# A change to a kernel

A Trainium2 kernel in Tile for eight cores. Each change is traced through the code before it is run; then its result is given, and at the end why.

## The inputs

From the reference program:

~~~python
D_MODEL = 1024
BATCH = 1
SEQ = 1024
DEPTH = 1
CHUNK = 64
N_META = 16
EPS = 1e-6
NEG = -1e30
ML_HEADS = 4
ML_DQK = 128
ML_DV = 256
ML_CONV = 4
GATE_CAP = 15.0
RT_HEADS = 4
RT_DQK = 128
RT_DV = 256
ROPE_BASE = 10000.0
D_MIX = ML_HEADS * ML_DV + RT_HEADS * RT_DV
COLUMN_SIZES = (
    ML_HEADS * ML_DQK,
    ML_HEADS * ML_DQK,
    ML_HEADS * ML_DV,
    ML_HEADS * ML_DV,
    ML_HEADS,
    ML_HEADS,
    RT_HEADS * RT_DQK,
    RT_HEADS * RT_DQK,
    RT_HEADS * RT_DV,
    RT_HEADS * RT_DV,
)
D_IN = sum(COLUMN_SIZES)
D_FF = 2816
FFN_CONV = 3
kernel_name = "hymba_mlstm_retention_convffn"
_drawn_inputs = setup_float32
def setup_float32(seed: int = 0) -> dict:
    key = jax.random.key(0)
    ks = jax.random.split(key, 20)
    f32 = jnp.float32
    nrm = lambda k, s, sc: jax.random.normal(k, s, f32) * sc
    return {
        "x": nrm(ks[0], (BATCH, SEQ, D_MODEL), 1.0),
        "meta_tokens": nrm(ks[1], (N_META, D_MODEL), 1.0),
        "norm_mix_g": 1.0 + nrm(ks[2], (DEPTH, D_MODEL), 0.02),
        "w_in": nrm(ks[3], (DEPTH, D_MODEL, D_IN), D_MODEL ** -0.5),
        "ml_conv_w": nrm(ks[4], (DEPTH, ML_CONV, 2 * ML_HEADS * ML_DQK), ML_CONV ** -0.5),
        "ml_b_i": nrm(ks[5], (DEPTH, ML_HEADS), 0.1),
        "ml_b_f": jnp.linspace(3.0, 6.0, ML_HEADS, dtype=f32)[None, :] + nrm(ks[6], (DEPTH, ML_HEADS), 0.1),
        "ml_norm_g": 1.0 + nrm(ks[7], (DEPTH, ML_HEADS * ML_DV), 0.02),
        "rt_norm_g": 1.0 + nrm(ks[8], (DEPTH, RT_HEADS * RT_DV), 0.02),
        "w_out": nrm(ks[9], (DEPTH, D_MIX, D_MODEL), D_MIX ** -0.5),
        "norm_ffn_g": 1.0 + nrm(ks[10], (DEPTH, D_MODEL), 0.02),
        "w_up": nrm(ks[11], (DEPTH, D_MODEL, D_FF), D_MODEL ** -0.5),
        "w_gate": nrm(ks[12], (DEPTH, D_MODEL, D_FF), D_MODEL ** -0.5),
        "ffn_conv_w": nrm(ks[13], (DEPTH, FFN_CONV, D_FF), FFN_CONV ** -0.5),
        "w_down": nrm(ks[14], (DEPTH, D_FF, D_MODEL), D_FF ** -0.5),
        "norm_final_g": 1.0 + nrm(ks[15], (D_MODEL,), 0.02),
    }
def setup_float32(seed=0):
    import zlib
    import numpy as np
    out = dict(_drawn_inputs(seed))
    spreads = {}
    factors = {'ml_b_i': 64.0,
     'ml_norm_g': 81.505,
     'rt_norm_g': 77.357,
     'norm_ffn_g': 12.533,
     'norm_final_g': 23.495}
    for name, (base, spread) in spreads.items():
        noise = np.random.default_rng([zlib.crc32(name.encode()), seed]).standard_normal(out[name].shape)
        drawn = base * np.exp(spread * noise) if base else spread * noise
        out[name] = __import__('jax').numpy.asarray(drawn.astype(out[name].dtype))
    for name, factor in factors.items():
        out[name] = (out[name] * factor).astype(out[name].dtype)
    return out
def setup_inputs():
    return {k: jnp.asarray(v).astype(jnp.bfloat16) for k, v in setup_float32(0).items()}
~~~

## The kernel

This version passes the check below. Parts that the changes do not touch are left out, as marked.

~~~python
import numpy as np
import ml_dtypes
import concourse.bass as bass
import concourse.tile as tile
from concourse import mybir
BF = mybir.dt.bfloat16
F32 = mybir.dt.float32
ACT = mybir.ActivationFunctionType
OP = mybir.AluOpType
AX = mybir.AxisListType
ALL = ("core_a", "core_b", "hbm")
GROUPS = [list(range(8))]
NEG = -1e30
EPS = 1e-6
T = 1040
def input_shard_spec():
    return {
        "w_up": (None, None, ALL),
        "w_gate": (None, None, ALL),
        "ffn_conv_w": (None, None, ALL),
    }
PC = {}
def _percore():
    cols = [("oh", 8), ("c15f", 9), ("addli", 9), ("ftab", 9), ("lgtab", 9), ("f", 1), ("f1", 1),
            ("fh", 1), ("f1h", 1), ("fe", 1), ("d3", 8)]
    n = 0
    for k, w in cols:
        PC[k] = (n, n + w)
        n += w
    tab = np.zeros((8, 128, n), np.float32)
    valid = np.ones((128, 9), np.float32)
    valid[16:, 0] = 0.0
    for c in range(8):
        f = 1.0 if c < 4 else 0.0
        h = c % 4
        def put(k, v):
            a, b = PC[k]
            tab[c, :, a:b] = v
        oh = np.zeros(8)
        oh[h] = 1
        oh[4 + h] = 1
        put("oh", oh)
        put("c15f", 15.0 * f * valid)
        put("addli", np.where(valid > 0, 0.0, NEG))
        put("ftab", f * valid)
        lg = np.log1p(-np.exp2(-(5.0 + h)))
        put("lgtab", (1 - f) * lg * valid)
        put("f", f)
        put("f1", 1 - f)
        put("fh", 0.5 * f)
        put("f1h", 0.5 * (1 - f))
        put("fe", f * 1e-3)
        d3 = np.zeros(8)
        d3[3] = d3[7] = 1 - f
        put("d3", d3)
    return tab
def _rope():
    d = 128
    inv = (10000.0 ** (-np.arange(0, d, 2, dtype=np.float64) / d))
    pos = np.arange(T) + 48.0
    ang = pos[None, :] * inv[:, None]
    tab = np.zeros((2, 128, 2, T), np.float32)
    tab[0, :, 0, :] = 0.5
    tab[1, :, 0, :] = np.concatenate([np.cos(ang)] * 2, 0)
    tab[1, :, 1, :] = np.concatenate([np.sin(ang)] * 2, 0)
    return tab.astype(ml_dtypes.bfloat16)
def _cbf():
    ident = np.eye(128)
    P = np.zeros((128, 128))
    for m in range(64):
# ... lines 71 to 73 left out
    E = np.zeros((128, 9, 128))
# ... lines 75 to 79 left out
def _cf32():
    tri = (np.arange(128)[:, None] <= np.arange(128)[None, :]).astype(np.float32)
    return np.concatenate([tri, np.eye(128), np.ones((128, 128))], 1).astype(np.float32)
def kernel(tc, ins, outs):
    nc = tc.nc
    out = outs[0]
    V, S, G, PE, SY = nc.vector, nc.scalar, nc.gpsimd, nc.tensor, nc.sync
    MM = PE.matmul
    pctab = _percore()
    d_pc = nc.inline_tensor(pctab, name="c_pc")
    d_rope = nc.inline_tensor(_rope(), name="c_rope")
    d_cb = nc.inline_tensor(_cbf(), name="c_bf")
    d_cf = nc.inline_tensor(_cf32(), name="c_f32")
    NPC = pctab.shape[2]
    pid = nc.partition_id()
# ... lines 95 to 97 left out
    offvo = head * 256 + isrt * 3080
# ... lines 99 to 101 left out
    with contextlib.ExitStack() as es:
        cp = es.enter_context(tc.sbuf_pool(name="const", bufs=1))
        ep_cm = tc.sbuf_pool(name="early", bufs=1)
        ep = ep_cm.__enter__()
        wk_cm = tc.sbuf_pool(name="worke", bufs=2)
        wk = wk_cm.__enter__()
        pst = es.enter_context(tc.psum_pool(name="pst", bufs=1))
        pmm = es.enter_context(tc.psum_pool(name="pmm", bufs=3))
        pgp = es.enter_context(tc.psum_pool(name="pgp", bufs=1))
        pat = es.enter_context(tc.psum_pool(name="pat", bufs=3))
        misc = pgp.tile([128, 512], F32, name="misc")
        mpos = [0]
        def mcol(n):
            a = mpos[0]
            mpos[0] += n
            assert mpos[0] <= 512
            return misc[:, a:a + n]
        def ptp(shape, dt=BF):
            return pst.tile(shape, dt, name="tp", tag="tp")
        def pab(shape):
            return pat.tile(shape, BF, name="atb", tag="at")
        def pm(shape):
            return pmm.tile(shape, F32, name="mm", tag="mm")
        def pa(shape):
            return pat.tile(shape, F32, name="at", tag="at")
        xm = ep.tile([16, 1024], BF, name="xm")
        xb = [ep.tile([128, 1024], BF, name=f"xb{i}") for i in range(8)]
        wvo = ep.tile([128, 8, 512], BF, name="wvo")
        wqk = ep.tile([128, 8, 256], BF, name="wqk")
        wg = ep.tile([128, 8, 8], BF, name="wg")
        g1 = cp.tile([128, 8], BF, name="g1")
        cb = cp.tile([128, 1664], BF, name="cb")
        cf = cp.tile([128, 384], F32, name="cf")
        pc = cp.tile([128, NPC], F32, name="pc")
        rope = ep.tile([128, 2, T], BF, name="rope")
        vecs = cp.tile([64, 128], BF, name="vecs")
        b8 = cp.tile([128, 8], BF, name="b8")
        V.memset(vecs[:], 0.0)
        wr = w_in[0].rearrange("(k p) n -> p k n", p=128)
        SY.dma_start(out=xb[0][:], in_=x[0, 0:128, :])
        SY.dma_start(out=cb[:], in_=d_cb[:, :])
        SY.dma_start(out=xb[1][:], in_=x[0, 128:256, :])
        SY.dma_start(out=xm[:], in_=ins["meta_tokens"][:, :])
        S.dma_start(out=wvo[:, :, 0:256], in_=wr[:, :, bass.ds(offvo + 1024, 256)])
        SY.dma_start(out=g1[:], in_=ins["norm_mix_g"][0].rearrange("(k p) -> p k", p=128))
        SY.dma_start(out=xb[2][:], in_=x[0, 256:384, :])
        SY.dma_start(out=wg[:], in_=wr[:, :, 3072:3080])
        SY.dma_start(out=xb[3][:], in_=x[0, 384:512, :])
        S.dma_start(out=wvo[:, :, 256:512], in_=wr[:, :, bass.ds(offvo + 2048, 256)])
        SY.dma_start(out=pc[:], in_=d_pc[bass.ds(pid, 1), :, :].rearrange("a p n -> (a p) n"))
        for i in range(4, 8):
            SY.dma_start(out=xb[i][:], in_=x[0, i * 128:(i + 1) * 128, :])
        cw = ins["ml_conv_w"]
        fcw = ins["ffn_conv_w"]
        G.dma_start(out=b8[:, 0:4], in_=ins["ml_b_i"][0:1, :].broadcast_to([128, 4]))
        G.dma_start(out=b8[:, 4:8], in_=ins["ml_b_f"][0:1, :].broadcast_to([128, 4]))
        SY.dma_start(out=vecs[0:4, :], in_=cw[0][:, bass.ds(head * 128, 128)])
        SY.dma_start(out=vecs[4:8, :], in_=cw[0][:, bass.ds(head * 128 + 512, 128)])
        SY.dma_start(out=cf[:], in_=d_cf[:, :])
        SY.dma_start(out=wqk[:, :, 0:128], in_=wr[:, :, bass.ds(offqk, 128)])
        SY.dma_start(out=wqk[:, :, 128:256], in_=wr[:, :, bass.ds(offqk + 512, 128)])
        SY.dma_start(out=vecs[16:24, :], in_=ins["norm_ffn_g"][0].rearrange("(k p) -> k p", p=128))
        SY.dma_start(out=vecs[24:32, :], in_=ins["norm_final_g"][:].rearrange("(k p) -> k p", p=128))
        SY.dma_start(out=vecs[32:34, :], in_=ins["ml_norm_g"][0][bass.ds(head * 256, 256)].rearrange("(k p) -> k p", p=128))
        SY.dma_start(out=vecs[34:36, :], in_=ins["rt_norm_g"][0][bass.ds(head * 256, 256)].rearrange("(k p) -> k p", p=128))
        SY.dma_start(out=vecs[36:42, :], in_=fcw[0][:, 0:256].rearrange("t (m p) -> t m p", p=128))
        SY.dma_start(out=vecs[42:45, 0:96], in_=fcw[0][:, 256:352])
        SY.dma_start(out=rope[:], in_=d_rope[bass.ds(isrt, 1), :, :, :].rearrange("a p s t -> (a p) s t"))
        own = [cp.tile([66, 1024], BF, name=f"own{i}") for i in range(2)]
        for hf in range(2):
            SY.dma_start(out=own[hf][0:64, :], in_=x[0][bass.ds(pid * 64 + hf * 512, 64), :])
        SY.dma_start(out=own[0][64:66, :], in_=ins["meta_tokens"][14:16, :])
        wo = cp.tile([128, 16, 1024], BF, name="wo")
        wor = ins["w_out"][0].rearrange("(t p) n -> p t n", p=128)
        for i in range(4):
            SY.dma_start(out=wo[:, i * 4:(i + 1) * 4, :], in_=wor[:, i * 4:(i + 1) * 4, :])
        wu = cp.tile([128, 8, 704], BF, name="wu")
        SY.dma_start(out=wu[:, :, 0:352], in_=ins["w_up"][0].rearrange("(k p) n -> p k n", p=128))
        SY.dma_start(out=wu[:, :, 352:704], in_=ins["w_gate"][0].rearrange("(k p) n -> p k n", p=128))
        wd = cp.tile([128, 8, 3, 1024], BF, name="wd")
        wdr = ins["w_down"][0].rearrange("(c f) n -> f c n", c=8)
        for t in range(3):
            r = 128 if t < 2 else 96
            SY.dma_start(out=wd[0:r, 0:4, t, :], in_=wdr[t * 128:t * 128 + r, 0:4, :])
            SY.dma_start(out=wd[0:r, 4:8, t, :], in_=wdr[t * 128:t * 128 + r, 4:8, :])
        ident = cb[:, 0:128]
        Pm = cb[:, 128:256]
        maskb = cb[:, 256:384]
        onesb = cb[:, 384:512]
        Eh = cb[:, 512:1664].rearrange("p (c n) -> p c n", c=9)
        tri = cf[:, 0:128]
        identf = cf[:, 128:256]
        onesf = cf[:, 256:384]
        def pcc(k):
            a, b = PC[k]
            return pc[:, a:b]
        nhalf = cp.tile([128, 8], F32, name="nhalf")
        V.memset(nhalf[:], -0.5)
        lowc = cp.tile([9, 128], F32, name="lowc")
        V.memset(lowc[:], -3e38)
        lne = cp.tile([128, 2], F32, name="lne")
        V.memset(lne[:, 0:1], float(np.log(1e-6)))
        V.memset(lne[:, 1:2], 1.0)
        def fold_g():
            V.tensor_tensor(wg[:], wg[:], g1[:].unsqueeze(2).broadcast_to([128, 8, 8]), OP.mult)
        def fold_vo(h):
            for k in range(8):
                V.tensor_scalar(wvo[:, k, h * 256:h * 256 + 256], wvo[:, k, h * 256:h * 256 + 256], g1[:, k:k + 1], None, OP.mult)
        def fold_qk():
            for k in range(8):
                V.tensor_scalar(wqk[:, k, :], wqk[:, k, :], g1[:, k:k + 1], None, OP.mult)
        vt = gn = dg = bsel = bi15 = None
        def params():
            nonlocal vt, gn, dg, bsel, bi15
            pv = pab([128, 64])
            PE.transpose(pv[:], vecs[:], ident[0:64, 0:64])
            vt = cp.tile([128, 64], F32, name="vt")
            V.tensor_copy(vt[:], pv[:])
            gn = cp.tile([128, 2], F32, name="gn")
            gtmp = cp.tile([128, 2], F32, name="gtmp")
            V.tensor_scalar(gtmp[:], vt[:, 34:36], pcc("f1"), None, OP.mult)
            V.scalar_tensor_tensor(gn[:], vt[:, 32:34], pcc("f"), gtmp[:], OP.mult, OP.add)
            weff = cp.tile([128, 8], F32, name="weff")
            V.scalar_tensor_tensor(weff[:], vt[:, 0:8], pcc("f"), pcc("d3"), OP.mult, OP.add)
            dg = cp.tile([128, 8, 128], BF, name="dg")
            for t in range(8):
                G.tensor_scalar(dg[:, t, :], ident, weff[:, t:t + 1], None, OP.mult)
            bs8 = cp.tile([128, 8], F32, name="bs8")
            V.tensor_tensor(bs8[:], b8[:], pcc("oh"), OP.mult)
            bsel = cp.tile([128, 2], F32, name="bsel")
            V.tensor_reduce(bsel[:], bs8[:].rearrange("p (a b) -> p a b", a=2), AX.X, OP.add)
            bi15 = cp.tile([128, 1], F32, name="bi15")
            V.tensor_scalar(bi15[:], bsel[:, 0:1], 1.0 / 15.0, None, OP.mult)
        uT = ep.tile([128, 8, T], BF, name="uT")
        vaug = ep.tile([128, 9, 258], BF, name="vaug")
        gate = ep.tile([128, 9, 256], BF, name="gate")
        qraw = ep.tile([128, T + 3], BF, name="qraw")
        kraw = ep.tile([128, T + 3], BF, name="kraw")
        qT = ep.tile([128, T], BF, name="qT")
        kT = ep.tile([128, T], BF, name="kT")
        V.memset(vaug[:, :, 256:258], 1.0)
        V.memset(qraw[:, 0:3], 0.0)
        V.memset(kraw[:, 0:3], 0.0)
        Cf = cp.tile([128, 257], F32, name="Cf")
        Cb = ep.tile([128, 8, 257], BF, name="Cb")
        def chunk_cols(c):
            return (0, 16) if c == 0 else (16 + (c - 1) * 128, 128)
        gt = cp.tile([128, 9, 8], F32, name="gt")
        V.memset(gt[:], 0.0)
        gpm = mcol(72).rearrange("p (c e) -> p c e", c=9)
        def front(c):
            c0, n = chunk_cols(c)
            xin = xm if c == 0 else xb[c - 1]
            ss = wk.tile([128, 4], F32, name="ss", bufs=4)
            xn = wk.tile([128, 1024], BF, name="xn", bufs=3)
            S.activation(xn[:n], xin[:n], ACT.Square, accum_out=ss[:n, 0:1])
            V.tensor_scalar(ss[:n, 1:2], ss[:n, 0:1], 1.0 / 1024, EPS, OP.mult, OP.add)
            G.tensor_tensor(ss[:n, 2:3], ss[:n, 1:2], nhalf[:n, 0:1], OP.pow)
            V.tensor_scalar(xn[:n], xin[:n], ss[:n, 2:3], None, OP.mult)
            tp = pab([128, 8, 128])
            for k in range(8):
                PE.transpose(tp[:, k, 0:n], xn[:n, k * 128:(k + 1) * 128], ident[0:n, 0:n])
            V.tensor_copy(uT[:, :, c0:c0 + n], tp[:, :, 0:n])
            for k in range(8):
                MM(gpm[:n, c, :], uT[:, k, c0:c0 + n], wg[:, k, :], start=(k == 0), stop=(k == 7))
        def vo(c):
            c0, n = chunk_cols(c)
            vo = pm([128, 512])
            for k in range(8):
                MM(vo[:n], uT[:, k, c0:c0 + n], wvo[:, k, :], start=(k == 0), stop=(k == 7))
            S.copy(vaug[:n, c, 0:256], vo[:n, 0:256])
            th = wk.tile([128, 256], F32, name="th")
            S.activation(th[:n], vo[:n, 256:512], ACT.Tanh, scale=0.5)
            Z = wk.tile([128, 256], F32, name="Z", bufs=1)
            V.tensor_scalar(Z[:n], vo[:n, 256:512], pcc("f1h")[:n], pcc("fh")[:n], OP.mult, OP.add)
            V.scalar_tensor_tensor(gate[:n, c, :], th[:n], 1.0, Z[:n], OP.add, OP.mult)
        def qk(c0, n):
            for wi, (raw, dst) in enumerate(((qraw, qT), (kraw, kT))):
                p = pm([128, 512])
                for k in range(8):
                    MM(p[:, 0:n], wqk[:, k, wi * 128:(wi + 1) * 128], uT[:, k, c0:c0 + n], start=(k == 0), stop=(k == 7))
                S.copy(raw[:, 3 + c0:3 + c0 + n], p[:, 0:n])
                a = pm([128, 512])
                for t in range(4):
                    MM(a[:, 0:n], dg[:, wi * 4 + t, :], raw[:, c0 + t:c0 + t + n], start=(t == 0), stop=(t == 3))
                b = pm([128, 512])
                MM(b[:, 0:n], Pm, raw[:, 3 + c0:3 + c0 + n], start=True, stop=True)
                th = wk.tile([128, 512], F32, name="thq", bufs=1)
                S.activation(th[:, 0:n], a[:, 0:n], ACT.Tanh, scale=0.5)
                X = wk.tile([128, 512], BF, name="X", bufs=1)
                V.scalar_tensor_tensor(X[:, 0:n], th[:, 0:n], pcc("fh"), rope[:, 0, c0:c0 + n], OP.mult, OP.add)
                r1 = X
                V.tensor_tensor(r1[:, 0:n], a[:, 0:n], X[:, 0:n], OP.mult)
                r2 = wk.tile([128, 512], BF, name="r2", bufs=1)
                V.tensor_tensor(r2[:, 0:n], b[:, 0:n], rope[:, 1, c0:c0 + n], OP.mult)
                V.tensor_tensor(dst[:, c0:c0 + n], r1[:, 0:n], r2[:, 0:n], OP.add)
        def gates():
            n = 9
            V.tensor_tensor(gt[:16, 0, :], gpm[:16, 0, :], pcc("oh")[:16], OP.mult)
            V.tensor_tensor(gt[:, 1:9, :], gpm[:, 1:9, :], pcc("oh")[:, None, :].broadcast_to([128, 8, 8]), OP.mult)
            sel = wk.tile([128, 9, 2], F32, name="sel", bufs=1)
            V.tensor_reduce(sel[:], gt[:].rearrange("p c (a b) -> p c a b", a=2), AX.X, OP.add)
            GB = wk.tile([128, 64], F32, name="GB", bufs=1)
            V.memset(GB[:], 0.0)
            gw = wk.tile([128, 6, 9], F32, name="gw", bufs=1)
            t1, LI, z, az, ez, LF = [gw[:, i, :] for i in range(6)]
            V.tensor_scalar(z, sel[:, :, 1], bsel[:, 1:2], None, OP.add)
            V.scalar_tensor_tensor(az, z, -1.0, z, OP.mult, OP.max)
            S.activation(ez, az, ACT.Exp, scale=-1.0)
            S.activation(az, ez, ACT.Ln, bias=lne[:, 1:2])
            S.activation(t1, sel[:, :, 0], ACT.Tanh, scale=1.0 / 15, bias=bi15[:])
            V.scalar_tensor_tensor(LF, z, 0.0, az, OP.min, OP.subtract)
            V.tensor_tensor(LF, LF, pcc("ftab"), OP.mult)
            V.tensor_tensor(LF, LF, pcc("lgtab"), OP.add)
            V.tensor_tensor(LI, t1, pcc("c15f"), OP.mult)
            V.tensor_tensor(LI, LI, pcc("addli"), OP.add)
            pB = mcol(9)
            MM(pB, tri, LF, start=True, stop=True)
            pr2 = mcol(9)
            MM(pr2[0:1], onesf[:, 0:1], LF, start=True, stop=True)
            V.tensor_copy(GB[:, 32:41], pB)
            V.tensor_tensor(GB[:, 0:9], LI, pB, OP.subtract)
            pT = mcol(128)
            PE.transpose(pT[0:64], GB[:], identf)
            M = wk.tile([9, 128], F32, name="M", bufs=1)
            V.tensor_tensor_scan(M[:], pT[0:9], lowc[:], -3e38, OP.max, OP.max)
            pr = mcol(9)
            MM(pr[0:1], M[:, 127:128], identf[0:9, 0:9], start=True, stop=True)
            mr = wk.tile([1, 64], F32, name="mr", bufs=1)
            V.memset(mr[:], 0.0)
            V.memset(mr[:, 0:1], NEG)
            prs = wk.tile([1, 32], F32, name="prs", bufs=1)
            V.tensor_copy(prs[:, 16:25], pr2[0:1])
            V.tensor_copy(prs[:, 0:9], pr[0:1])
            V.tensor_tensor_scan(mr[:, 1:10], prs[:, 0:9], prs[:, 16:25], NEG, OP.max, OP.add)
            V.tensor_tensor(mr[:, 16:25], mr[:, 0:9], prs[:, 0:9], OP.max)
            V.tensor_tensor(mr[:, 32:41], mr[:, 0:9], mr[:, 16:25], OP.subtract)
            pcol = mcol(1)
            MM(pcol[0:9], mr[:, 0:9], onesf[0:1, 0:1], start=True, stop=True)
            pbc = mcol(48)
            MM(pbc, onesf[0:1, :], mr[:, 0:48], start=True, stop=True)
            mpc = wk.tile([9, 1], F32, name="mpc", bufs=1)
            V.tensor_copy(mpc[:], pcol[0:9])
            nmu = wk.tile([9, 128], F32, name="nmu", bufs=1)
            V.tensor_scalar(nmu[:], M[:], mpc[:], -1.0, OP.max, OP.mult)
            Rs = wk.tile([128, 128], BF, name="Rs", bufs=1)
            V.memset(Rs[:], 0.0)
            V.tensor_copy(Rs[0:9, :], nmu[:])
            rr = wk.tile([9, 128], F32, name="rr", bufs=1)
            V.tensor_tensor(rr[:], nmu[:], Rs[0:9, :], OP.subtract)
            mid = wk.tile([9, 128], BF, name="mid", bufs=1)
            V.tensor_copy(mid[:], rr[:])
            V.tensor_copy(Rs[32:41, :], mid[:])
            V.tensor_tensor(Rs[64:73, :], rr[:], mid[:], OP.subtract)
            bc = wk.tile([128, 48], F32, name="bc", bufs=1)
            V.tensor_copy(bc[:], pbc)
            pmc = mcol(9)
            PE.transpose(pmc, nmu[:], identf[0:9, 0:9])
            gx = wk.tile([128, 5, 9], F32, name="gx", bufs=1)
            Gs, wc, dec, enm, mc = [gx[:, i, :] for i in range(5)]
            V.tensor_scalar(Gs, GB[:, 0:9], float(np.log(128.0 ** -0.5)), None, OP.add)
            V.tensor_tensor(wc, Gs, bc[:, 16:25], OP.subtract)
            S.activation(wc, wc, ACT.Exp)
            S.activation(dec, bc[:, 32:41], ACT.Exp)
            V.tensor_tensor(mc, pmc, GB[:, 32:41], OP.subtract)
            S.activation(enm, mc, ACT.Exp, scale=2.0, bias=lne[:, 0:1])
            return Rs, Gs, bc, enm, wc, dec
        snd = [cp.tile([128, 8, 2, 66], BF, name="sndA"), cp.tile([128, 8, 2, 64], BF, name="sndB")]
        def attn0(gs):
            Rs, Gs, bc, enm, wc, dec = gs
            D = mcol(16)[0:16]
            MM(D, Eh[:, 0, 0:16], Rs[:, 0:16], start=True, stop=False)
            MM(D, ident[:, 0:16], maskb[:, 0:16], start=False, stop=True)
            W = wk.tile([16, 16], BF, name="W0", bufs=1)
            S.activation(W[:], D, ACT.Exp, bias=Gs[0:16, 0:1])
            s = mcol(16)[0:16]
            MM(s, kT[:, 0:16], qT[:, 0:16], start=True, stop=True)
            sT = wk.tile([16, 16], BF, name="sT0", bufs=1)
            V.tensor_tensor(sT[:], s, W[:], OP.mult)
            tk = ptp([128, 8, 128])
            PE.transpose(tk[0:16, 0, :], kT[:, 0:16], ident)
            kw = wk.tile([16, 128], BF, name="kw0", bufs=1)
            V.tensor_scalar(kw[:], tk[0:16, 0, :], wc[0:16, 0:1], None, OP.mult)
            Z = pa([128, 512])
            dn = mcol(2)
            MM(Z[:, 256:512], kw[:], vaug[0:16, 0, 0:256], start=True, stop=True)
            MM(dn[:, 0:1], kw[:], vaug[0:16, 0, 256:257], start=True, stop=True)
            V.tensor_copy(Cf[:, 0:256], Z[:, 256:512])
            V.tensor_copy(Cf[:, 256:257], dn[:, 0:1])
            S.copy(Cb[:, 0, :], Cf[:])
            H = Z[0:16, 0:256]
            MM(H, sT[:], vaug[0:16, 0, 0:256], start=True, stop=True)
            MM(dn[0:16, 1:2], sT[:], vaug[0:16, 0, 256:257], start=True, stop=True)
            st = wk.tile([16, 6], F32, name="st0", bufs=1)
            V.bn_stats(st[:], H)
            mv = wk.tile([16, 2], F32, name="mv0", bufs=1)
            V.bn_aggr(mv[:], st[:])
            ad = wk.tile([16, 4], F32, name="ad0", bufs=1)
            S.activation(ad[:, 0:1], dn[0:16, 1:2], ACT.Square, scale=pcc("fe")[0:16])
            V.scalar_tensor_tensor(ad[:, 1:2], ad[:, 0:1], enm[0:16, 0:1], mv[:, 1:2], OP.max, OP.add)
            G.tensor_tensor(ad[:, 2:3], ad[:, 1:2], nhalf[0:16, 0:1], OP.pow)
            y = wk.tile([16, 256], BF, name="y0", bufs=1)
            V.tensor_scalar(y[:], H, mv[:, 0:1], ad[:, 2:3], OP.subtract, OP.mult)
            V.tensor_tensor(y[:], y[:], gate[0:16, 0, :], OP.mult)
            for t in range(2):
                PE.transpose(tk[:, 1 + t, 0:16], y[:, t * 128:(t + 1) * 128], ident[0:16, 0:16])
            for t in range(2):
                V.tensor_scalar(snd[0][:, :, t, 0:2], tk[:, 1 + t:2 + t, 14:16].broadcast_to([128, 8, 2]), gn[:, t:t + 1], None, OP.mult)
        def attn(hf, gs):
# ... lines 411 to 418 left out
            W = wk.tile([128, 4, 128], BF, name="W", bufs=1)
# ... lines 420 to 426 left out
            kw = wk.tile([128, 4, 128], BF, name="kw", bufs=1)
# ... lines 428 to 431 left out
            E = wk.tile([128, 4, 128], BF, name="E", bufs=1)
# ... lines 433 to 443 left out
            for jp in range(2):
                U = pa([128, 2, 256])
# ... lines 446 to 456 left out
            st = wk.tile([128, 4, 6], F32, name="st", bufs=1)
            mv = wk.tile([128, 4, 2], F32, name="mv", bufs=1)
            ad = wk.tile([128, 4, 4], F32, name="ad", bufs=1)
            y = wk.tile([128, 4, 256], BF, name="y", bufs=1)
            Hs = []
            for jp in range(2):
                H = pa([128, 2, 256])
# ... lines 464 to 479 left out
            for jp in range(2):
                V.tensor_scalar(y[:, jp * 2, :], Hs[jp][:, 0, :], mv[:, jp * 2, 0:1], ad[:, 2, jp * 2:jp * 2 + 1], OP.subtract, OP.mult)
                S.activation(y[:, jp * 2 + 1, :], Hs[jp][:, 1, :], ACT.Identity, bias=ad[:, 3, jp * 2 + 1:jp * 2 + 2], scale=ad[:, 2, jp * 2 + 1:jp * 2 + 2])
                V.tensor_tensor(y[:, jp * 2:jp * 2 + 2, :], y[:, jp * 2:jp * 2 + 2, :], gate[:, f + jp * 2:f + jp * 2 + 2, :], OP.mult)
                for jj in range(2):
                    j = jp * 2 + jj
                    for t in range(2):
                        PE.transpose(th[:, t, j, :], y[:, j, t * 128:(t + 1) * 128], ident)
            sd = snd[hf]
            o = 2 if hf == 0 else 0
            V.tensor_scalar(sd[:, :, 0, o:o + 64], th[:, 0].rearrange("p j (a b) -> p (j a) b", a=2), gn[:, 0:1], None, OP.mult)
            S.activation(sd[:, :, 1, o:o + 64], th[:, 1].rearrange("p j (a b) -> p (j a) b", a=2), ACT.Copy, scale=gn[:, 1:2])
        rh = [cp.tile([128, 8, 2, 66], BF, name="rhA"), cp.tile([128, 8, 2, 64], BF, name="rhB")]
        def xchg(dst, src, pat, a2a=True):
            with tc.collective(replica_groups=GROUPS, shared_outs=[dst], sems=1) as cc:
                (rv,) = cc.sems
                if a2a:
                    inc = cc.remote_dma_broadcast_einops(dst, src, remote_sem=rv, rearrange=pat)
                else:
                    inc = cc.remote_dma_broadcast_einops(dst, src, remote_sem=rv, repeat=pat)
                cc.wait_inc(rv, inc, acquire=[dst])
        halves = [[1, 2, 3, 4], [5, 6, 7, 8]]
        pieces = [[(0, 264), (264, 264)], [(528, 512)]]
        def send(hf):
            xchg(rh[hf][:].rearrange("p r t n -> p r (t n)"), snd[hf][:].rearrange("p r t n -> p r (t n)"), "R p S f -> S p R f")
        for c in (1, 0, 2):
            front(c)
            if c == 1:
                fold_g()
        fold_vo(0)
        fold_vo(1)
        vo(1)
        vo(0)
        front(3)
        front(4)
        vo(2)
        vo(3)
        for c in (5, 6, 7, 8):
            front(c)
        params()
        gs = gates()
        vo(4)
        fold_qk()
        for (c0, n) in pieces[0]:
            qk(c0, n)
        attn0(gs)
        attn(0, gs)
        send(0)
        for c in halves[1]:
            vo(c)
        for (c0, n) in pieces[1]:
            qk(c0, n)
        attn(1, gs)
        send(1)
        wk_cm.__exit__(None, None, None)
        ep_cm.__exit__(None, None, None)
        lp = es.enter_context(tc.sbuf_pool(name="late", bufs=1, reuse_waits="tile"))
        h1 = [lp.tile([128, 8, 66], F32, name="h1A"), lp.tile([128, 8, 64], F32, name="h1B")]
        us = [lp.tile([128, 8, 64], BF, name=f"us{i}") for i in range(2)]
        uh = lp.tile([128, 8, 2], BF, name="uh")
        sqt = [lp.tile([128, 8, 66], BF, name=f"sq{i}") for i in range(2)]
        hgt = [lp.tile([128, 8, 66], F32, name=f"hg{i}") for i in range(2)]
        sml = [lp.tile([66, 72], F32, name=f"sml{i}") for i in range(2)]
        ua = [lp.tile([128, 8, 8, 64], BF, name=f"ua{i}") for i in range(2)]
        upS = lp.tile([128, 3, 2 + 1024], BF, name="upS")
        asd = [lp.tile([128, 8, 3, 64], BF, name=f"asd{i}") for i in range(2)]
        ard = [lp.tile([128, 8, 3, 64], BF, name=f"ard{i}") for i in range(2)]
        wk = es.enter_context(tc.sbuf_pool(name="workl", bufs=2, reuse_waits="tile"))
        def rstd_col(src, n, hf):
            sq = sqt[hf]
            S.activation(sq[:, :, 0:n], src, ACT.Square)
            pss = mcol(1)
            for k in range(8):
                MM(pss[0:n], sq[:, k, 0:n], onesb[:, 0:1], start=(k == 0), stop=(k == 7))
            rc = sml[hf][:, 68:70]
            V.tensor_scalar(rc[0:n, 0:1], pss[0:n], 1.0 / 1024, EPS, OP.mult, OP.add)
            G.tensor_tensor(rc[0:n, 1:2], rc[0:n, 0:1], nhalf[0:n, 0:1], OP.pow)
            return rc
        def mix(hf):
            n = 66 if hf == 0 else 64
            no = n - 64
            xo = ptp([128, 8, 66])
            for k in range(8):
                PE.transpose(xo[:, k, 0:n], own[hf][0:n, k * 128:(k + 1) * 128], ident[0:n, 0:n])
            h = h1[hf]
            if no:
                V.tensor_copy(h[:, :, 2:66], xo[:, :, 0:64])
                V.tensor_copy(h[:, :, 0:2], xo[:, :, 64:66])
            else:
                V.tensor_copy(h[:], xo[:, :, 0:64])
            for b in range(2):
                p = pm([128, 4, 66])
                for m in range(4):
                    nt = b * 4 + m
                    for kt in range(16):
                        MM(p[:, m, 0:n], wo[:, kt, nt * 128:(nt + 1) * 128], rh[hf][:, kt // 2, kt % 2, :], start=(kt == 0), stop=(kt == 15))
                V.tensor_tensor(h[:, b * 4:b * 4 + 4, :], h[:, b * 4:b * 4 + 4, :], p[:, :, 0:n], OP.add)
            rc = rstd_col(h[:], n, hf)
            dgr = sml[hf]
            V.tensor_scalar(dgr[0:n, 0:n], identf[0:n, 0:n], rc[0:n, 1:2], None, OP.mult)
            pb = mcol(66)
            MM(pb[:, 0:n], onesf[0:n, :], dgr[0:n, 0:n], start=True, stop=True)
            hg = hgt[hf]
            V.tensor_tensor(hg[:, :, 0:n], h[:], vt[:, 16:24].unsqueeze(2).broadcast_to([128, 8, n]), OP.mult)
            V.tensor_tensor(us[hf][:], hg[:, :, no:n], pb[:, None, no:n].broadcast_to([128, 8, 64]), OP.mult)
            if no:
                V.tensor_tensor(uh[:], hg[:, :, 0:2], pb[:, None, 0:2].broadcast_to([128, 8, 2]), OP.mult)
            xchg(ua[hf][:].rearrange("p r k n -> p r (k n)"), us[hf][:].rearrange("p k n -> p (k n)"), "R p f -> S p R f", a2a=False)
        def ffn(hf):
            if True:
                V.memset(asd[hf][96:128, :, 2, :], 0.0)
            for m in range(3):
# ... lines 592 to 605 left out
                def cw_(t):
                    i = 36 + t * 2 + m if m < 2 else 42 + t
                    return vt[0:r, i:i + 1]
                a0 = wk.tile([128, 512], F32, name="a0")
                V.tensor_scalar(a0[0:r], upS[0:r, m, o:o + 512], cw_(0), None, OP.mult)
                a1 = wk.tile([128, 512], F32, name="a1")
                V.scalar_tensor_tensor(a1[0:r], upS[0:r, m, o + 1:o + 513], cw_(1), a0[0:r], OP.mult, OP.add)
                a2 = wk.tile([128, 512], F32, name="a2")
                V.scalar_tensor_tensor(a2[0:r], upS[0:r, m, o + 2:o + 514], cw_(2), a1[0:r], OP.mult, OP.add)
                th = wk.tile([128, 512], F32, name="thf")
                S.activation(th[0:r], a2[0:r], ACT.Tanh, scale=0.5)
                sl = wk.tile([128, 512], F32, name="sl")
# ... lines 618 to 621 left out
        yo = [lp.tile([64, 1024], BF, name=f"yo{i}") for i in range(2)]
        ya = [lp.tile([64, 8, 1024], BF, name=f"ya{i}", tag="ya", bufs=1) for i in range(1)]
        def down(hf):
# ... lines 625 to 633 left out
            y = wk.tile([128, 8, 64], F32, name="yf", bufs=1)
            V.tensor_tensor(y[:], h1[hf][:, :, no:no + 64], p[:], OP.add)
            rc = rstd_col(y[:], 64, hf)
            yg = wk.tile([128, 8, 64], F32, name="yg", bufs=1)
# ... lines 638 to 643 left out
            if hf:
                ya.append(lp.tile([64, 8, 1024], BF, name="ya1", tag="ya", bufs=1))
# ... lines 646 to 654 left out
~~~

## The check

Each version is built for the chip and then run in the instruction-level simulator with its race detector on. The run must end, and the outputs must be finite and agree with the reference within bounds. A version can fail by a data race, a semaphore race, a deadlock, NaN or inf, wrong values, a read of memory that it has not written, or a refusal by the build. The simulator fills memory that was never written with NaN and refuses most reads of bytes that still belong to an earlier tile. Tile gives a tile its slot at its first write; tiles of one tag take their slots in the order in which the code first writes them, while other ready work may be reordered; a deadlock over slots is found when the kernel is built.

## Change 1, to the kernel above

~~~diff
--- before.py
+++ after.py
@@ -21,7 +21,7 @@
     }
 PC = {}
 def _percore():
-    cols = [("oh", 8), ("c15f", 9), ("addli", 9), ("ftab", 9), ("lgtab", 9), ("f", 1), ("f1", 1),
+    cols = [("oh", 8), ("c15f", 9), ("addli", 9), ("ftab", 9), ("nftab", 9), ("lgtab", 9), ("f", 1), ("f1", 1),
             ("fh", 1), ("f1h", 1), ("fe", 1), ("d3", 8)]
     n = 0
     for k, w in cols:
@@ -43,6 +43,7 @@
         put("c15f", 15.0 * f * valid)
         put("addli", np.where(valid > 0, 0.0, NEG))
         put("ftab", f * valid)
+        put("nftab", -f * valid)
         lg = np.log1p(-np.exp2(-(5.0 + h)))
         put("lgtab", (1 - f) * lg * valid)
         put("f", f)
@@ -138,34 +139,35 @@
         b8 = cp.tile([128, 8], BF, name="b8")
         V.memset(vecs[:], 0.0)
         wr = w_in[0].rearrange("(k p) n -> p k n", p=128)
+        cw = ins["ml_conv_w"]
+        fcw = ins["ffn_conv_w"]
         SY.dma_start(out=xb[0][:], in_=x[0, 0:128, :])
-        SY.dma_start(out=cb[:], in_=d_cb[:, :])
+        SY.dma_start(out=cb[:, 0:128], in_=d_cb[:, 0:128])
         SY.dma_start(out=xb[1][:], in_=x[0, 128:256, :])
         SY.dma_start(out=xm[:], in_=ins["meta_tokens"][:, :])
+        SY.dma_start(out=g1[:], in_=ins["norm_mix_g"][0].rearrange("(k p) -> p k", p=128))
+        SY.dma_start(out=wg[:], in_=wr[:, :, 3072:3080])
+        SY.dma_start(out=xb[2][:], in_=x[0, 256:384, :])
+        SY.dma_start(out=xb[3][:], in_=x[0, 384:512, :])
+        SY.dma_start(out=pc[:], in_=d_pc[bass.ds(pid, 1), :, :].rearrange("a p n -> (a p) n"))
         S.dma_start(out=wvo[:, :, 0:256], in_=wr[:, :, bass.ds(offvo + 1024, 256)])
-        SY.dma_start(out=g1[:], in_=ins["norm_mix_g"][0].rearrange("(k p) -> p k", p=128))
-        SY.dma_start(out=xb[2][:], in_=x[0, 256:384, :])
-        SY.dma_start(out=wg[:], in_=wr[:, :, 3072:3080])
-        SY.dma_start(out=xb[3][:], in_=x[0, 384:512, :])
-        S.dma_start(out=wvo[:, :, 256:512], in_=wr[:, :, bass.ds(offvo + 2048, 256)])
-        SY.dma_start(out=pc[:], in_=d_pc[bass.ds(pid, 1), :, :].rearrange("a p n -> (a p) n"))
         for i in range(4, 8):
             SY.dma_start(out=xb[i][:], in_=x[0, i * 128:(i + 1) * 128, :])
-        cw = ins["ml_conv_w"]
-        fcw = ins["ffn_conv_w"]
         G.dma_start(out=b8[:, 0:4], in_=ins["ml_b_i"][0:1, :].broadcast_to([128, 4]))
         G.dma_start(out=b8[:, 4:8], in_=ins["ml_b_f"][0:1, :].broadcast_to([128, 4]))
         SY.dma_start(out=vecs[0:4, :], in_=cw[0][:, bass.ds(head * 128, 128)])
         SY.dma_start(out=vecs[4:8, :], in_=cw[0][:, bass.ds(head * 128 + 512, 128)])
-        SY.dma_start(out=cf[:], in_=d_cf[:, :])
+        SY.dma_start(out=vecs[16:24, :], in_=ins["norm_ffn_g"][0].rearrange("(k p) -> k p", p=128))
+        SY.dma_start(out=vecs[24:32, :], in_=ins["norm_final_g"][:].rearrange("(k p) -> k p", p=128))
         SY.dma_start(out=wqk[:, :, 0:128], in_=wr[:, :, bass.ds(offqk, 128)])
         SY.dma_start(out=wqk[:, :, 128:256], in_=wr[:, :, bass.ds(offqk + 512, 128)])
-        SY.dma_start(out=vecs[16:24, :], in_=ins["norm_ffn_g"][0].rearrange("(k p) -> k p", p=128))
-        SY.dma_start(out=vecs[24:32, :], in_=ins["norm_final_g"][:].rearrange("(k p) -> k p", p=128))
+        SY.dma_start(out=cf[:], in_=d_cf[:, :])
         SY.dma_start(out=vecs[32:34, :], in_=ins["ml_norm_g"][0][bass.ds(head * 256, 256)].rearrange("(k p) -> k p", p=128))
         SY.dma_start(out=vecs[34:36, :], in_=ins["rt_norm_g"][0][bass.ds(head * 256, 256)].rearrange("(k p) -> k p", p=128))
         SY.dma_start(out=vecs[36:42, :], in_=fcw[0][:, 0:256].rearrange("t (m p) -> t m p", p=128))
         SY.dma_start(out=vecs[42:45, 0:96], in_=fcw[0][:, 256:352])
+        SY.dma_start(out=cb[:, 128:1664], in_=d_cb[:, 128:1664])
+        SY.dma_start(out=wvo[:, :, 256:512], in_=wr[:, :, bass.ds(offvo + 2048, 256)])
         SY.dma_start(out=rope[:], in_=d_rope[bass.ds(isrt, 1), :, :, :].rearrange("a p s t -> (a p) s t"))
         own = [cp.tile([66, 1024], BF, name=f"own{i}") for i in range(2)]
         for hf in range(2):
@@ -202,8 +204,17 @@
         lne = cp.tile([128, 2], F32, name="lne")
         V.memset(lne[:, 0:1], float(np.log(1e-6)))
         V.memset(lne[:, 1:2], 1.0)
+        ecol = cp.tile([128, 9], F32, name="ecol")
+        V.memset(ecol[:], float(np.e))
+        warm = cp.tile([128, 1], F32, name="warm")
+        S.activation(warm[:], lne[:, 1:2], ACT.Ln)
+        wgs = ep.tile([128, 8, 2], BF, name="wgs")
         def fold_g():
             V.tensor_tensor(wg[:], wg[:], g1[:].unsqueeze(2).broadcast_to([128, 8, 8]), OP.mult)
+            wgt = ep.tile([128, 8, 8], F32, name="wgt")
+            V.tensor_tensor(wgt[:], wg[:], pcc("oh")[:, None, :].broadcast_to([128, 8, 8]), OP.mult)
+            with nc.allow_low_precision(reason="one-hot selection, a single non-zero term"):
+              V.tensor_reduce(wgs[:], wgt[:].rearrange("p k (a b) -> p k a b", a=2), AX.X, OP.add)
         def fold_vo(h):
             for k in range(8):
                 V.tensor_scalar(wvo[:, k, h * 256:h * 256 + 256], wvo[:, k, h * 256:h * 256 + 256], g1[:, k:k + 1], None, OP.mult)
@@ -225,7 +236,9 @@
             V.scalar_tensor_tensor(weff[:], vt[:, 0:8], pcc("f"), pcc("d3"), OP.mult, OP.add)
             dg = cp.tile([128, 8, 128], BF, name="dg")
             for t in range(8):
-                G.tensor_scalar(dg[:, t, :], ident, weff[:, t:t + 1], None, OP.mult)
+                V.tensor_scalar(dg[:, t, :], ident, weff[:, t:t + 1], None, OP.mult)
+        def bparams():
+            nonlocal bsel, bi15
             bs8 = cp.tile([128, 8], F32, name="bs8")
             V.tensor_tensor(bs8[:], b8[:], pcc("oh"), OP.mult)
             bsel = cp.tile([128, 2], F32, name="bsel")
@@ -246,9 +259,8 @@
         Cb = ep.tile([128, 8, 257], BF, name="Cb")
         def chunk_cols(c):
             return (0, 16) if c == 0 else (16 + (c - 1) * 128, 128)
-        gt = cp.tile([128, 9, 8], F32, name="gt")
-        V.memset(gt[:], 0.0)
-        gpm = mcol(72).rearrange("p (c e) -> p c e", c=9)
+        gpm = mcol(18).rearrange("p (c e) -> p c e", c=9)
+        V.memset(gpm[:, 0, :], 0.0)
         def front(c):
             c0, n = chunk_cols(c)
             xin = xm if c == 0 else xb[c - 1]
@@ -263,18 +275,27 @@
                 PE.transpose(tp[:, k, 0:n], xn[:n, k * 128:(k + 1) * 128], ident[0:n, 0:n])
             V.tensor_copy(uT[:, :, c0:c0 + n], tp[:, :, 0:n])
             for k in range(8):
-                MM(gpm[:n, c, :], uT[:, k, c0:c0 + n], wg[:, k, :], start=(k == 0), stop=(k == 7))
-        def vo(c):
-            c0, n = chunk_cols(c)
-            vo = pm([128, 512])
-            for k in range(8):
-                MM(vo[:n], uT[:, k, c0:c0 + n], wvo[:, k, :], start=(k == 0), stop=(k == 7))
-            S.copy(vaug[:n, c, 0:256], vo[:n, 0:256])
-            th = wk.tile([128, 256], F32, name="th")
-            S.activation(th[:n], vo[:n, 256:512], ACT.Tanh, scale=0.5)
-            Z = wk.tile([128, 256], F32, name="Z", bufs=1)
-            V.tensor_scalar(Z[:n], vo[:n, 256:512], pcc("f1h")[:n], pcc("fh")[:n], OP.mult, OP.add)
-            V.scalar_tensor_tensor(gate[:n, c, :], th[:n], 1.0, Z[:n], OP.add, OP.mult)
+                MM(gpm[:n, c, :], uT[:, k, c0:c0 + n], wgs[:, k, :], start=(k == 0), stop=(k == 7))
+        def vpart(c, m):
+            p = pm([128, 2, 256])
+            n = chunk_cols(c)[1]
+            for i in range(m):
+                c0 = chunk_cols(c + i)[0]
+                for k in range(8):
+                    MM(p[:n, i, :], uT[:, k, c0:c0 + n], wvo[:, k, 0:256], start=(k == 0), stop=(k == 7))
+            S.copy(vaug[:n, c:c + m, 0:256], p[:n, 0:m, :])
+        def opart(c, m):
+            p = pm([128, 2, 256])
+            n = chunk_cols(c)[1]
+            for i in range(m):
+                c0 = chunk_cols(c + i)[0]
+                for k in range(8):
+                    MM(p[:n, i, :], uT[:, k, c0:c0 + n], wvo[:, k, 256:512], start=(k == 0), stop=(k == 7))
+            th = wk.tile([128, 2, 256], F32, name="th", tag="th", bufs=2)
+            S.activation(th[:n, 0:m], p[:n, 0:m, :], ACT.Tanh, scale=0.5)
+            Z = wk.tile([128, 2, 256], BF, name="Z", bufs=1)
+            S.activation(Z[:n, 0:m], p[:n, 0:m, :], ACT.Identity, scale=pcc("f1h")[:n], bias=pcc("fh")[:n])
+            V.scalar_tensor_tensor(gate[:n, c:c + m, :], th[:n, 0:m], 1.0, Z[:n, 0:m], OP.add, OP.mult)
         def qk(c0, n):
             for wi, (raw, dst) in enumerate(((qraw, qT), (kraw, kT))):
                 p = pm([128, 512])
@@ -286,7 +307,7 @@
                     MM(a[:, 0:n], dg[:, wi * 4 + t, :], raw[:, c0 + t:c0 + t + n], start=(t == 0), stop=(t == 3))
                 b = pm([128, 512])
                 MM(b[:, 0:n], Pm, raw[:, 3 + c0:3 + c0 + n], start=True, stop=True)
-                th = wk.tile([128, 512], F32, name="thq", bufs=1)
+                th = wk.tile([128, 512], F32, name="thq", tag="th", bufs=2)
                 S.activation(th[:, 0:n], a[:, 0:n], ACT.Tanh, scale=0.5)
                 X = wk.tile([128, 512], BF, name="X", bufs=1)
                 V.scalar_tensor_tensor(X[:, 0:n], th[:, 0:n], pcc("fh"), rope[:, 0, c0:c0 + n], OP.mult, OP.add)
@@ -297,32 +318,31 @@
                 V.tensor_tensor(dst[:, c0:c0 + n], r1[:, 0:n], r2[:, 0:n], OP.add)
         def gates():
             n = 9
-            V.tensor_tensor(gt[:16, 0, :], gpm[:16, 0, :], pcc("oh")[:16], OP.mult)
-            V.tensor_tensor(gt[:, 1:9, :], gpm[:, 1:9, :], pcc("oh")[:, None, :].broadcast_to([128, 8, 8]), OP.mult)
-            sel = wk.tile([128, 9, 2], F32, name="sel", bufs=1)
-            V.tensor_reduce(sel[:], gt[:].rearrange("p c (a b) -> p c a b", a=2), AX.X, OP.add)
             GB = wk.tile([128, 64], F32, name="GB", bufs=1)
             V.memset(GB[:], 0.0)
             gw = wk.tile([128, 6, 9], F32, name="gw", bufs=1)
-            t1, LI, z, az, ez, LF = [gw[:, i, :] for i in range(6)]
-            V.tensor_scalar(z, sel[:, :, 1], bsel[:, 1:2], None, OP.add)
-            V.scalar_tensor_tensor(az, z, -1.0, z, OP.mult, OP.max)
-            S.activation(ez, az, ACT.Exp, scale=-1.0)
-            S.activation(az, ez, ACT.Ln, bias=lne[:, 1:2])
-            S.activation(t1, sel[:, :, 0], ACT.Tanh, scale=1.0 / 15, bias=bi15[:])
-            V.scalar_tensor_tensor(LF, z, 0.0, az, OP.min, OP.subtract)
-            V.tensor_tensor(LF, LF, pcc("ftab"), OP.mult)
-            V.tensor_tensor(LF, LF, pcc("lgtab"), OP.add)
+            t1, LI, z, az, m0, lz = [gw[:, i, :] for i in range(6)]
+            V.tensor_scalar(z, gpm[:, :, 1], bsel[:, 1:2], None, OP.add)
+            V.scalar_tensor_tensor(az, z, -1.0, z, OP.mult, OP.min)
+            G.tensor_tensor(lz, ecol[:], az, OP.pow)
+            V.scalar_tensor_tensor(m0, z, 0.0, pcc("ftab"), OP.min, OP.mult)
+            V.tensor_tensor(m0, m0, pcc("lgtab"), OP.add)
+            S.activation(lz, lz, ACT.Ln, bias=lne[:, 1:2])
+            S.activation(t1, gpm[:, :, 0], ACT.Tanh, scale=1.0 / 15, bias=bi15[:])
+            V.tensor_tensor(lz, lz, pcc("nftab"), OP.mult)
             V.tensor_tensor(LI, t1, pcc("c15f"), OP.mult)
             V.tensor_tensor(LI, LI, pcc("addli"), OP.add)
             pB = mcol(9)
-            MM(pB, tri, LF, start=True, stop=True)
+            MM(pB, tri, m0, start=True, stop=False)
+            MM(pB, tri, lz, start=False, stop=True)
             pr2 = mcol(9)
-            MM(pr2[0:1], onesf[:, 0:1], LF, start=True, stop=True)
-            V.tensor_copy(GB[:, 32:41], pB)
+            MM(pr2[0:1], onesf[:, 0:1], m0, start=True, stop=False)
+            MM(pr2[0:1], onesf[:, 0:1], lz, start=False, stop=True)
             V.tensor_tensor(GB[:, 0:9], LI, pB, OP.subtract)
+            Bc = wk.tile([128, 9], F32, name="Bc", bufs=1)
             pT = mcol(128)
             PE.transpose(pT[0:64], GB[:], identf)
+            V.tensor_copy(Bc[:], pB)
             M = wk.tile([9, 128], F32, name="M", bufs=1)
             V.tensor_tensor_scan(M[:], pT[0:9], lowc[:], -3e38, OP.max, OP.max)
             pr = mcol(9)
@@ -343,10 +363,10 @@
             mpc = wk.tile([9, 1], F32, name="mpc", bufs=1)
             V.tensor_copy(mpc[:], pcol[0:9])
             nmu = wk.tile([9, 128], F32, name="nmu", bufs=1)
-            V.tensor_scalar(nmu[:], M[:], mpc[:], -1.0, OP.max, OP.mult)
             Rs = wk.tile([128, 128], BF, name="Rs", bufs=1)
             V.memset(Rs[:], 0.0)
-            V.tensor_copy(Rs[0:9, :], nmu[:])
+            V.tensor_scalar(nmu[:], M[:], mpc[:], -1.0, OP.max, OP.mult)
+            V.tensor_scalar(Rs[0:9, :], M[:], mpc[:], -1.0, OP.max, OP.mult)
             rr = wk.tile([9, 128], F32, name="rr", bufs=1)
             V.tensor_tensor(rr[:], nmu[:], Rs[0:9, :], OP.subtract)
             mid = wk.tile([9, 128], BF, name="mid", bufs=1)
@@ -363,7 +383,7 @@
             V.tensor_tensor(wc, Gs, bc[:, 16:25], OP.subtract)
             S.activation(wc, wc, ACT.Exp)
             S.activation(dec, bc[:, 32:41], ACT.Exp)
-            V.tensor_tensor(mc, pmc, GB[:, 32:41], OP.subtract)
+            V.tensor_tensor(mc, pmc, Bc[:], OP.subtract)
             S.activation(enm, mc, ACT.Exp, scale=2.0, bias=lne[:, 0:1])
             return Rs, Gs, bc, enm, wc, dec
         snd = [cp.tile([128, 8, 2, 66], BF, name="sndA"), cp.tile([128, 8, 2, 64], BF, name="sndB")]
@@ -502,33 +522,31 @@
         pieces = [[(0, 264), (264, 264)], [(528, 512)]]
         def send(hf):
             xchg(rh[hf][:].rearrange("p r t n -> p r (t n)"), snd[hf][:].rearrange("p r t n -> p r (t n)"), "R p S f -> S p R f")
-        for c in (1, 0, 2):
+        fold_g()
+        bparams()
+        for c in (1, 2, 0, 3, 4, 5, 6, 7, 8):
             front(c)
-            if c == 1:
-                fold_g()
-        fold_vo(0)
-        fold_vo(1)
-        vo(1)
-        vo(0)
-        front(3)
-        front(4)
-        vo(2)
-        vo(3)
-        for c in (5, 6, 7, 8):
-            front(c)
+            if c == 4:
+                fold_vo(0)
+        gs = gates()
         params()
-        gs = gates()
-        vo(4)
         fold_qk()
+        for c in (1, 3, 5, 7):
+            vpart(c, 2)
+        vpart(0, 1)
         for (c0, n) in pieces[0]:
             qk(c0, n)
+        fold_vo(1)
+        opart(0, 1)
         attn0(gs)
+        opart(1, 2)
+        opart(3, 2)
         attn(0, gs)
         send(0)
-        for c in halves[1]:
-            vo(c)
         for (c0, n) in pieces[1]:
             qk(c0, n)
+        opart(5, 2)
+        opart(7, 2)
         attn(1, gs)
         send(1)
         wk_cm.__exit__(None, None, None)
@@ -558,7 +576,7 @@
         def mix(hf):
             n = 66 if hf == 0 else 64
             no = n - 64
-            xo = ptp([128, 8, 66])
+            xo = pmm.tile([128, 8, 66], BF, name="xo", tag="mm")
             for k in range(8):
                 PE.transpose(xo[:, k, 0:n], own[hf][0:n, k * 128:(k + 1) * 128], ident[0:n, 0:n])
             h = h1[hf]
~~~

### Trace

1. The diff, in its order.
   - `_percore`: new column block `nftab` (9); NPC goes from 57 to 66.
   - DMA list: `cb` is split at column 128; the second half of `wvo` moves to `SY`; other loads change place.
   - New `ecol`, `warm`, `wgs`, `wgt`; `fold_g` selects two gate columns.
   - `dg` is built on `V`; `bparams` is split from `params`.
   - `gt` is gone; `gpm` has 18 columns of bank `misc`, and chunk 0 gets a memset.
   - `vo` becomes `vpart` and `opart`, with two chunks per `mm` bank; `th` and `thq` share tag `th`.
   - `gates`: softplus through `pow`, two-matmul sums in `pB` and `pr2`, new `Bc`, `Rs` computed directly.
   - Call order changes; `xo` goes from tag `tp` to tag `mm`.

2. Tables. `put("nftab", -f * valid)` fills [128, 9] in every core's row. `pc` is sized by `NPC = pctab.shape[2]`, and `PC` is built from the same list, so all later offsets shift together.

3. DMAs. Do the split loads cover their tiles? `cb[:, 0:128]` plus `cb[:, 128:1664]` is the whole tile. `wvo` columns 0:256 and 256:512 are both still loaded. Every `vecs` row group of the old list reappears once: 0:4, 4:8, 16:24, 24:32, 32:34, 34:36, 36:42 and 42:45. `cw` and `fcw` are bound before use. Nothing is dropped.

4. `fold_g` now runs before every `front`. It reads `wg`, `g1` and `pc`, all loaded above. `wgt` is wg times the one-hot, in fp32; the reduction over "b" of 4 leaves [128, 8, 2], which is the shape of `wgs`. `oh` has ones at h and 4+h, so each sum has one non-zero term, and that term is a product of a bf16 value with 1: bf16 output is exact. The bf16 reduction sits under `nc.allow_low_precision`. Column 0 is the i gate and column 1 the f gate, matching `gpm[:, :, 0]` and `gpm[:, :, 1]`.

5. Is all of `gpm` written before `gates` reads 128 rows of 9 chunks? Chunks 1 to 8 are written on 128 rows by `MM(gpm[:n, c, :], ...)`. Chunk 0 is written on 16 rows only. The other 112 rows come from `V.memset(gpm[:, 0, :], 0.0)`, a 4-byte write, which is legal in PSUM. The Trainium skill's PSUM page says a start matmul clears bits and not data, and that partitions not written in a touched quadrant keep their data. So rows 16 to 31 stay 0. The memset and that matmul overlap in one tile, so the tracked write order holds. z there is `bsel`, which is finite.

6. The gate arithmetic. az = min(-z, z) = -|z|; lz = e^az on GpSimd, with SBUF operands only; then ln(lz + 1) with bias 1. m0 = min(z, 0)·f + lgtab and lz·(-f), so m0 + lz equals the old LF. `ecol` is memset over [128, 9]. `ftab` is zero on invalid rows. The values match.

7. Accumulation hazard: `MM(pB, tri, m0, start=True, stop=False)`, then `MM(pB, tri, lz, start=False, stop=True)`, then `MM(pr2[0:1], ..., start=True, stop=False)`, all in bank `misc`. Can the first `pr2` matmul, ready as soon as m0 is, move between the two pB matmuls? If so, the start would clear the bits of quadrant 0, and the second pB matmul would overwrite rows 0 to 31, giving wrong values. All four write slices of the one tile `misc`, in one bank. Tile tracks overlap by bank within a tensor; for two TensorE instructions that gives queue order, so the traced order stands on PE. The skill's PSUM page says matmuls start and complete in program order. In that order, pB is complete before `pr2` starts. The data of pB survive the later starts, because only bits are cleared. The hazard closes on bank-level tracking, and remains the narrowest point.

8. `Bc` is copied from pB after the transpose into `pT`, whose columns are different. GB columns 32:41 are now the memset zeros; the transpose still reads written data, and only `pT[0:9]` is used. `mc` subtracts `Bc` from `pmc`, with one PSUM input. `Rs[0:9]` repeats the max/mult of nmu and rounds to bf16, the same value as the old copy; its memset precedes it. `mcol` use shrinks by 54 from `gpm`, so the 512 assertion is safer than before.

9. `vpart(c, m)`: [128, 2, 256] fp32 is 2048 bytes, one bank. For c = 1, i = 0 does eight matmuls in columns 0:256, then i = 1 starts in 256:512; the first group is complete by then, in issue order. Middle call c = 5 and last pair c = 7 cover chunks 5 to 8, and c = 0 uses m = 1, n = 16. `vaug` receives chunks 0 to 8 before `attn0`. `opart` runs 0, then (1,2), (3,4) before `attn(0)`, then (5,6), (7,8) before `attn(1)`, matching `halves`.

10. `opart` operands: Identity on ScalarE from PSUM with [P, 1] fp32 scale and bias gives g·f1h + fh. Bf16 Z adds one rounding before the bf16 gate, a small error. The STT takes th fp32 and Z bf16, both in SBUF, starting at partition 0. `fold_vo(1)` precedes the first `opart`, and `fold_vo(0)` (after front 4) precedes the first `vpart`.

11. Slots of tag `th`, two buffers: qk(0) takes two, qk(264) two, then opart 0, 1, 3, qk(528) two, opart 5 and 7. Each is freed by the DVE op that follows its Tanh, and that op waits on no later `th`. Z and X have one buffer and are freed the same way. In `mm`, three buffers, `xo` is freed by the copies into `h`, before `p` is needed. No cycle appears. `xo` is 8·66·2 = 1056 bytes, rows of 132 bytes with even counts, so transpose words stay aligned.

12. Names: `bparams()` sets `bsel` and `bi15` before `gates()`; `params()` follows `gates()`, but dg, gn and vt are first used in `qk`, `attn0` and `mix`, after it. `warm` reads `lne` after its memset.

13. Space, at 32-byte padding. const 115296; early 73728; worke as printed 23072; total 212096 against about 212,800. The change itself: const +32 +64 +32 -288, early +32 +256, worke -96 +64, net +96 bytes. `th` plus `thq` was 2048 + 2048 and is now 4096; Z stays at 1024. Lines of `attn` are left out and may hold another tile, so the exact margin cannot be formed; the printed sum fits with about 700 to spare. PSUM remains 1 + 3 + 1 + 3 = 8 banks.

14. `dg` on `V` uses bf16 `ident` with an fp32 [P, 1] scalar, a legal form. `pow` on `G` with two SBUF inputs matches the engine's reach, and neither operand touches PSUM.

15. Weighing: no certain fault was found. The riskiest new access is the split sum in `pB` beside `pr2`, closed by one-bank order on TensorE; the 96 bytes of growth come second. The forecast is that the version should pass.

Verdict before the run: it passes the check (chance of passing: 80 in 100).

### Result

The version passed the check.

## Why change 1 passed

A near version read memory that it had not written, or went out of bounds:

~~~text
concourse.bass_interp.WorkerFailure: Worker process crashed during simulation: 1 (exit code 1), 2 (exit code 1), 3 (exit code 1), 4 (exit code 1), 5 (exit code 1), 6 (exit code 1), 7 (exit code 1), 8 (exit code 1)
Worker 1 raised RuntimeError: Attempt to read data for sbuf tensor gate_207 (id: 38) accessed memory that's uninitialized
(The other workers' errors are in this exception's `raised`, and on stderr.)
~~~

From that version to this one:

~~~diff
--- before.py
+++ after.py
@@ -538,8 +538,8 @@
             qk(c0, n)
         fold_vo(1)
+        opart(0, 1)
         attn0(gs)
         opart(1, 2)
         opart(3, 2)
-        opart(0, 1)
         attn(0, gs)
         send(0)
~~~

The place that the near version breaks is the gate of chunk 0. In `attn0`, `V.tensor_tensor(y[:], y[:], gate[0:16, 0, :], OP.mult)` reads rows 0 to 15 of `gate` chunk 0.

The old code filled them with `vo(0)`, well before `attn0(gs)`. The change removes `vo`, so the only writer of those bytes is now `opart(0, 1)`, through `V.scalar_tensor_tensor(gate[:n, c:c + m, :], ...)` with n = 16.

Tile orders a read after the writes traced before it, so a writer called later is no producer for that read. The passing version calls `opart(0, 1)` ahead of `attn0(gs)`.

The near version differs by that one line alone, called after `opart(3, 2)`. Its message names uninitialized `gate_207`. It does not name the reading instruction, but the moved call passes only `attn0(gs)`, `opart(1, 2)` and `opart(3, 2)`. The two `opart` calls only write `gate`, so the read is the multiply in `attn0`; chunks 0 to 4 are all filled before `attn(0, gs)` in both versions. The rule that decides comes from the check: never-written memory may as a rule not be read.

The split sums also hold. `pB` and `pr2` are slices of one `misc` tile in one bank, and their four matmuls keep queue order on TensorE, so the start for `pr2` comes after `pB` is complete.

The trace in hindsight. The forecast was right. Step 9 came nearest: it lists `opart` as running "0, then (1,2), (3,4) before `attn(0)`". That is weaker than what decides the case, because the near version also runs all three before `attn(0, gs)`. No step quotes the read `gate[0:16, 0, :]` in `attn0` or sets it against `opart(0, 1)`; step 9 checks only `vaug` against `attn0`.

Recounted: 57 and 66 columns, 54 fewer `misc` columns, 96 bytes of growth, about 700 bytes spare in the printed sum.

The result settles that the tiles of step 13 fit, which rested on left-out lines of `attn`, though not the exact margin; and it bears out the bank order of step 7 in the simulator, for the order that was built. The chip was not run.

To carry over. When a producer is split into parts and its calls are moved, take each index of the buffer, here `gate` chunk 0 apart from chunks 1 to 8, and find its writer ahead of its first reader in call order.
